# A change to a kernel

A Trainium2 kernel in Tile. Each change is traced through the code before it is run; then its result is given, and at the end why.

## The inputs

From the reference program:

~~~python
D_MODEL = 1024
BATCH = 1
SEQ = 256
DEPTH = 2
HEAD_DIM = 64
N_HEADS_TOTAL = D_MODEL // HEAD_DIM
N_HEADS_A = N_HEADS_TOTAL // 4
N_HEADS_B = N_HEADS_TOTAL // 4
N_HEADS_C = N_HEADS_TOTAL // 2
N_KV_C = N_HEADS_C // 4
N_IDX_HEADS = 4
IDX_DIM = HEAD_DIM
TOPK_MAX = 256
WINDOW = 128
BLOCK = 128
ROPE_THETA = 10000.0
NORM_EPS = 1e-6
MIX_WIDTH = N_HEADS_TOTAL * HEAD_DIM
D_FF = -(-8 * D_MODEL // (3 * 256)) * 256
_COLS = (N_HEADS_A * HEAD_DIM, HEAD_DIM, HEAD_DIM,
         N_IDX_HEADS * IDX_DIM, IDX_DIM, N_IDX_HEADS,
         N_HEADS_B * HEAD_DIM, N_HEADS_B * HEAD_DIM, N_HEADS_B * HEAD_DIM,
         N_HEADS_C * HEAD_DIM, N_KV_C * HEAD_DIM, N_KV_C * HEAD_DIM)
IN_COLS = sum(_COLS)
CTX_LEN = 256
GRID_W = 64
EPS = 1e-6
A_HEADS = 4
A_QK = 128
A_V = 256
A_WIDTH = A_HEADS * A_V
A_CHUNK = 64
F_BIAS_LO = 3.0
F_BIAS_HI = 6.0
B_HEADS = 8
B_QK = 64
B_V = 128
B_WIDTH = B_HEADS * B_V
B_QBLOCK = 128
ROPE_AXIS_DIM = B_QK // 2
C_GROUPS = 4
N_BRANCH = 3
def setup_inputs(seed=0):
    out = dict(first_inputs(seed))
    for name, value in second_inputs(seed + 1).items():
        if name != "x":
            out[name + "_2"] = value
    return out
def setup_inputs(seed=0):
    import zlib
    import numpy as np
    out = dict(_drawn_inputs(seed))
    spreads = {}
    factors = {'ln1': 3.11,
     'ln2': 6.24,
     'qn_a': 8.0,
     'kn_a': 8.0,
     'qn_c': 8.0,
     'kn_c': 8.0,
     'sinks': 8.0,
     'g_out': 5.735,
     'norm_w_2': 8.0,
     'b_ada_2': 3.649,
     'a_norm_w_2': 8.0,
     'q_norm_w_2': 8.0,
     'k_norm_w_2': 8.0,
     'lambda_q1_2': 8.0,
     'lambda_k1_2': 8.0,
     'lambda_q2_2': 6.339,
     'lambda_k2_2': 8.0,
     'subln_w_2': 8.0}
    for name, (base, spread) in spreads.items():
        noise = np.random.default_rng([zlib.crc32(name.encode()), seed]).standard_normal(out[name].shape)
        drawn = base * np.exp(spread * noise) if base else spread * noise
        out[name] = jnp.asarray(drawn.astype(out[name].dtype))
    for name, factor in factors.items():
        out[name] = (out[name] * factor).astype(out[name].dtype)
    return out
~~~

## The kernel

This version passes the check below. Parts that the changes do not touch are left out, as marked.

~~~python
import math
from contextlib import ExitStack
import concourse.bass as bass
import concourse.tile as tile
from concourse import mybir
F32 = mybir.dt.float32
F32R = mybir.dt.float32r
I32 = mybir.dt.int32
AF = mybir.ActivationFunctionType
ALU = mybir.AluOpType
AX = mybir.AxisListType
PSUM = bass.MemoryType.PSUM
# ... lines 13 to 15 left out
L = 256
T2 = 2 * L
DEPTH = 2
KC = D // 128
WB = 256
D_FF = 2816
FC = D_FF // 128
EPS = 1e-6
QA, KA, VA, QI, KI, WI, QB, VB = 0, 256, 320, 384, 640, 704, 708, 1220
# ... lines 25 to 43 left out
class Pipe:
# ... lines 45 to 49 left out
    def add(self, gen, after=(), group=None, limit=0):
        it = Pipe.Item(gen, list(after), group, limit)
        self.waiting.append(it)
        return it
    def advance(self, it):
        try:
            it.due = self.t + (next(it.gen) or 1)
        except StopIteration:
            it.done = True
            self.live.remove(it)
    def step(self, starts=1, only=None):
        self.t += 1
        for it in list(self.live):
            if it.due <= self.t and (only is None or it in only):
                self.advance(it)
        for it in list(self.waiting):
            if starts >= 1 and (only is None or it in only) and all(a.done for a in it.after) and (
                    it.group is None or sum(i.group == it.group for i in self.live) < it.limit):
                starts -= 1
                self.waiting.remove(it)
                self.live.append(it)
                self.advance(it)
        return starts
    def needed(self, items):
        todo, out = list(items), []
        while todo:
            it = todo.pop()
            if it.done or it in out:
                continue
            out.append(it)
            todo += it.after
            if it.group is not None:
                todo += [i for i in self.live if i.group == it.group]
        return out
class Norm:
    pass
class Program:
    def __init__(self, tc, stack, args, out, order=None, upto=None):
        self.tc, self.nc, self.a, self.out, self.stack, self.upto = tc, tc.nc, args, out, stack, upto
        self.dry = order is None
# ... lines 90 to 95 stand in the diff
        self.blk = {}
        self.consumed = set()
        self.split_done = set()
    def pool(self, name, side="left"):
        return self.tc.tile_pool(name=name, bufs=1, side=side, reuse_waits="tile")
    def ps(self, tag):
        return self.psum.tile([128, 512], F32, name="ps_" + tag, tag="ps_" + tag, bufs=self.banks[tag])
    def load_const(self, name, pool):
        src = self.a[name]
        t = pool.tile(list(src.shape), F32, name=name)
        self.nc.scalar.dma_start(t, src)
        return t
    def fetch(self, j):
        kind, kch, pieces = self.order[j]
        bufs = self.wbufs[0]
        i = j - bufs
        if i >= 0 and i not in (self.consumed if self.order[i][0] == "g" else self.split_done):
# ... lines 113 to 115 left out
        v = t[:, :kch * n].rearrange("p (k c) -> p k c", k=kch)
        o = 0
        for name, l, r, c, w in pieces:
            src = self.a[name][l][r:r + 128 * kch, c:c + w]
            self.nc.sync.dma_start(v[:, :, o:o + w], src.rearrange("(k p) c -> p k c", p=128))
# ... lines 121 to 123 left out
    def split_half(self, force=False):
        while self.ns < self.nd and self.order[self.ns][0] == "g":
# ... lines 126 to 129 left out
        w = [i for i in range(j) if self.order[i][0] == "w"]
# ... lines 131 to 133 left out
        kch = self.order[j][1]
        n = sum(p[4] for p in self.order[j][2])
        if self.half == 0:
            for i, nm in ((1, "whi"), (2, "wlo")):
                t = self.wp.tile([128, KC * WB], F32R, name=nm, tag=nm, bufs=self.wbufs[1])
                self.blk[j][i] = t[:, :kch * n].rearrange("p (k c) -> p k c", k=kch)
        k0, k1 = ((0, (kch + 1) // 2), ((kch + 1) // 2, kch))[self.half]
        hi, lo = self.blk[j][1], self.blk[j][2]
        if k1 > k0:
            self.nc.scalar.copy(hi[:, k0:k1], raw[:, k0:k1])
            self.nc.vector.tensor_tensor(lo[:, k0:k1], raw[:, k0:k1], hi[:, k0:k1].bitcast(F32), op=ALU.subtract)
# ... lines 145 to 150 left out
    def ahead(self):
        if self.dry:
            return
        while self.nd < len(self.order) and self.fetch(self.nd):
            self.nd += 1
    def take(self, pieces, kch=KC):
        spec = ("w", kch, tuple(pieces))
        if self.dry:
            self.order.append(spec)
            return Nothing(), Nothing()
        j = self.nt
        assert self.order[j] == spec, (self.order[j], spec)
        self.ahead()
        while j not in self.split_done:
            assert self.split_half(), j
            self.ahead()
        self.nt += 1
        self.cur = j
        return self.blk[j][1], self.blk[j][2]
    def drop(self, back=0):
        if not self.dry:
            w = [i for i in range(self.nt) if self.order[i][0] == "w"]
            self.consumed.add(w[-1 - back])
            self.ahead()
    def take_g(self, name, l, r, c, n):
        spec = ("g", 1, ((name, l, r, c, n),))
        if self.dry:
            self.order.append(spec)
            return Nothing()
        j = self.nt
        assert self.order[j] == spec, (self.order[j], spec)
        self.ahead()
        assert self.nd > j
        self.nt += 1
        self.consumed.add(j)
        return self.blk[j][0][:, 0]
    def tick(self):
# ... lines 188 to 193 stand in the diff
        n = 0
        while True:
            need = self.pipe.needed(items if items is not None else self.pipe.live + self.pipe.waiting)
            if not need:
                return
            self.pipe.step(starts, need)
            if not self.dry:
                self.split_half()
                self.ahead()
            n += 1
            if fill and n % fill == 0:
                self.fill()
    def split(self, src, hi, lo, act=True):
        if act:
            self.nc.scalar.copy(hi, src)
# ... lines 209 to 226 stand in the diff
                 KC)
        self.tick()
    def transposes(self, ps, blocks):
        for o, src in blocks:
            self.nc.tensor.transpose(ps[:, o:o + 128], src, self.ident)
    def rsqrt(self, v, y, t, e=None):
        e = e or self.nc.vector
        e.tensor_scalar(y.bitcast(I32), v.bitcast(I32), -0.5, float(0x5F3759DF), op0=ALU.mult, op1=ALU.add)
        for _ in range(3):
            if e is self.nc.vector:
                e.scalar_tensor_tensor(t, y, -0.5, y, op0=ALU.mult, op1=ALU.mult)
                e.tensor_tensor(t, t, v, op=ALU.mult)
                e.scalar_tensor_tensor(y, t, 1.5, y, op0=ALU.add, op1=ALU.mult)
            else:
                e.tensor_tensor(t, y, y, op=ALU.mult)
                e.tensor_tensor(t, t, v, op=ALU.mult)
                e.tensor_scalar(t, t, -0.5, 1.5, op0=ALU.mult, op1=ALU.add)
                e.tensor_tensor(y, y, t, op=ALU.mult)
    def norm_begin(self, pool, A, xa=None, tag=""):
        n = Norm()
        n.pool, n.A, n.tag = pool, A, tag
        n.xa = pool.tile([128, KC, L], F32, name="xa" + tag) if xa is None else xa
# ... lines 249 to 251 left out
    def norm_chunk(self, n, xt, k):
        nc = self.nc
        sq = n.acc if k == 0 else n.pool.tile([128, L], F32, name="sq" + n.tag, bufs=3)
        nc.scalar.activation(out=sq, in_=xt[:, k], func=AF.Square)
        if 0 < k < KC - 2:
            nc.gpsimd.tensor_tensor(n.acc, n.acc, sq, op=ALU.add)
        elif k:
            n.last.append(sq)
        if n.A is not None:
            nc.scalar.activation(out=n.xa[:, k], in_=xt[:, k], func=AF.Copy, scale=n.A[:, k:k + 1])
    def norm_scale(self, n, xt, A):
        n.A = A
        for k in range(KC):
            self.nc.scalar.activation(out=n.xa[:, k], in_=xt[:, k], func=AF.Copy, scale=A[:, k:k + 1])
    def norm_rstd(self, n):
        nc = self.nc
        ps = self.ps("s")[:, :L]
# ... lines 269 to 272 left out
        nc.scalar.activation(out=y, in_=ps, func=AF.Ln, bias=self.eps)
        nc.scalar.activation(out=y, in_=y, func=AF.Exp, scale=-0.5)
        nc.vector.scalar_tensor_tensor(t, y, -0.5, y, op0=ALU.mult, op1=ALU.mult)
        nc.vector.scalar_tensor_tensor(t, ps, EPS, t, op0=ALU.add, op1=ALU.mult)
        nc.vector.scalar_tensor_tensor(y, t, 1.5, y, op0=ALU.add, op1=ALU.mult)
        n.y = y
    def norm_apply(self, n, sh, hi, lo, o=0):
        nc = self.nc
        hi, lo = hi[:, :, o:o + L], lo[:, :, o:o + L]
# ... lines 282 to 284 left out
        for k in range(KC):
            nc.scalar.activation(out=hi[:, k], in_=n.xa[:, k], func=AF.Identity, bias=sh[:, k:k + 1])
            nc.vector.scalar_tensor_tensor(lo[:, k], n.xa[:, k], sh[:, k:k + 1], hi[:, k].bitcast(F32), op0=ALU.add,
                                           op1=ALU.subtract)
    def conditioning(self):
# ... lines 290 to 292 left out
        nc.scalar.activation(out=th, in_=c, func=AF.Tanh, scale=0.5)
# ... lines 294 to 296 left out
        nc.vector.tensor_scalar(self.c1, th[:, 0, :, None].to_broadcast([128, KC, 32]), 0.5, None, op0=ALU.mult)
        for s in range(2):
            nc.vector.tensor_scalar(self.c2[:, :, 16 * s:16 * s + 16],
                                    th[:, 1 + s, :, None].to_broadcast([128, KC, 16]), 0.5, None, op0=ALU.mult)
    def gemv(self, name, l, g, tw, act, outs):
        nc = self.nc
        q = tw // 128
        ps = self.ps("g")
        for k in range(KC):
# ... lines 306 to 309 left out
            if k < KC - 1:
                yield
        sb = self.pg.tile([128, 512], F32, name="gsb")
        nc.scalar.copy(sb[:, :tw], ps[:, :tw])
        yield
        pt = self.ps("t")
        self.transposes(pt, [(i * 128, sb[:, i * 128:(i + 1) * 128]) for i in range(q)])
        v = pt[:, :q * 128].rearrange("p (q j m) -> p j q m", q=q, j=4)
# ... lines 318 to 320 left out
        yield
    def mod_gemv(self, l, g):
        s = slice(16 * g, 16 * g + 16)
        return self.gemv("w_mod", l, g, 512, self.c1, [(0, self.bmod[:, l, s], self.mod[l][:, s])])
    def ada_gemv(self, l, g):
        s = slice(12 * g, 12 * g + 12)
        return self.gemv("w_ada_2", l, g, 384, self.c2, [(0, self.bada[:, l, s], self.ada[l][0][:, s]),
                                                         (16, self.bada[:, l, s], self.ada[l][1][:, s])])
    def fill(self, n=1):
        for _ in range(n):
            while self.pending:
                try:
                    next(self.pending[0])
# ... lines 334 to 341 stand in the diff
        self.nc.vector.scalar_tensor_tensor(A, sc, 1.0, ln, op0=ALU.add, op1=ALU.mult)
        return A
    def tables(self, l):
        nc, a = self.nc, self.a
        rows = self.pc1.tile([128, ROWS1], F32, name="rows1")
        nc.gpsimd.dma_start(rows, a["rows1"][l:l + 1].to_broadcast([128, ROWS1]))
        cosf, sins = self.rope1[:, 0], self.rope1[:, 1]
        tabs = {"i": (cosf, sins)}
        for i, nm in enumerate(("qa", "ka", "qc", "kc")):
            g = rows[:, 64 * i:64 * i + 64]
            t = self.pc1.tile([128, 2, 2, 64], F32, name="tab_" + nm)
            nc.gpsimd.tensor_tensor(t[:, 0], cosf, g[:, None, :].to_broadcast([128, 2, 64]), op=ALU.mult)
            nc.gpsimd.tensor_tensor(t[:, 1, :, :32], sins[:, :, :32],
                                    g[:, None, 32:].to_broadcast([128, 2, 32]), op=ALU.mult)
            nc.gpsimd.tensor_tensor(t[:, 1, :, 32:], sins[:, :, 32:],
# ... lines 357 to 372 stand in the diff
        nc = self.nc
        pa, pipe = self.pa, self.pipe
        tabs, sinks = self.tabs[l]
        mk = self.masks
        causal = lambda i: mk[:, 2:4].rearrange("p a b -> p (a b)")[:, L - 128 * (i + 1):]
        band = lambda i: mk[:, 0:2].rearrange("p a b -> p (a b)")[:, L - 128 * (i + 1):]
        PA = pa.tile([128, 2, 708], F32, name="PA")
        PC = pa.tile([128, 2, 1024], F32, name="PC")
        qkbT = pa.tile([128, 4, L], F32, name="qkbT")
        kk = pa.tile([128, 2, 2, 128], F32, name="kk")
        RC = pa.tile([128, 2, 5, 128], F32, name="RC")
        aT = pa.tile([128, 6, L], F32, name="aT")
        cT = pa.tile([128, 5, L], F32, name="cT")
        madd = pa.tile([128, 2, L], F32, name="madd")
        aB = pa.tile([128, 4, 384], F32, name="aB")
        O = pa.tile([128, 2, 16, 64], F32, name="O")
        ss = pa.tile([128, 2, 15], F32, name="ss")
        rs = pa.tile([128, 2, 15], F32, name="rs")
        st = pa.tile([128, 2, 15], F32, name="sst")
        l2 = pa.tile([128, 2, 16], F32, name="l2")
        nc.vector.memset(l2, EPS)
        def flat(t):
# ... lines 395 to 406 stand in the diff
                return kk[:, i, b // 5]
            c = 128 * b if b < 2 else QI + 128 * (b - 3)
            return PA[:, i, c:c + 128]
        def turn(R, dst, b0, n):
            ps = self.ps("t")
            self.transposes(ps, [(256 * b + 128 * i, R(b0 + b, i)) for b in range(n) for i in range(2)])
            nc.scalar.copy(dst[:, b0:b0 + n], ps[:, :n * L].rearrange("p (b t) -> p b t", b=n))
        def turns(R, dst, parts):
            for b0, n in parts:
                turn(R, dst, b0, n)
            yield
        def idx_score(i):
            n = 128 * (i + 1)
            sc = scratch()
            for e in range(2):
                ps = self.ps("s").rearrange("p (b s) -> p b s", b=2)
                for b in range(2):
                    nc.tensor.matmul(ps[:, b, :n], lhsT=aT[64 * e:64 * e + 64, 3 + b, 128 * i:128 * i + 128],
                                     rhs=aT[64 * e:64 * e + 64, 5, :n], start=True, stop=True)
                nc.scalar.activation(out=sc[:, e:4:2, :n], in_=ps[:, :, :n], func=AF.Relu)
            wi = pa.tile([128, 4], F32, name="wi", bufs=2)
            nc.vector.tensor_scalar(wi, PA[:, i, WI:WI + 4], 0.0625, None, op0=ALU.mult)
            yield
            w0 = pa.tile([128, L], F32, name="idx_w", bufs=2)[:, :n]
            nc.vector.scalar_tensor_tensor(w0, sc[:, 0, :n], wi[:, 0:1], causal(i), op0=ALU.mult, op1=ALU.add)
            for hh in range(1, 4):
                nc.vector.scalar_tensor_tensor(w0, sc[:, hh, :n], wi[:, hh:hh + 1], w0, op0=ALU.mult, op1=ALU.add)
            yield
            for r in range(8):
                m8 = pa.tile([128, 8], F32, name="m8", bufs=2)
                nc.vector.max(m8, w0)
                nc.vector.match_replace(w0, m8, w0, -3e38)
                if r % 2:
# ... lines 440 to 471 stand in the diff
            hs = slice(64 * half, 64 * half + 64)
            parts = [(s, L - 128 * s, slice(256 * s, 256 * s + L - 128 * s)) for s in range(2)]
            for s, n, o in parts:
                ps = self.ps("s")[:, :2 * n].rearrange("p (b t) -> p b t", b=2)
                for b in range(2):
                    nc.tensor.matmul(ps[:, b], lhsT=qkbT[hs, 2 + b, 128 * s:128 * s + 128],
                                     rhs=qkbT[hs, b, 128 * s:], start=True, stop=True)
                nc.scalar.copy(zs[:, :, o], ps)
            nc.scalar.activation(out=sp, in_=zs, func=AF.Abs)
            nc.scalar.activation(out=sp, in_=sp, func=AF.Exp, scale=-1.0)
            nc.scalar.activation(out=sp, in_=sp, func=AF.Ln, bias=1.0)
            yield
            nc.vector.scalar_tensor_tensor(sp, zs, 0.0, sp, op0=ALU.max, op1=ALU.add)
            for o in (0, 256):
                nc.vector.tensor_tensor(sp[:, :, o:o + 128], sp[:, :, o:o + 128],
                                        self.mask("lt")[:, None, :].to_broadcast([128, 2, 128]), op=ALU.mult)
                nc.gpsimd.tensor_tensor(zs[:, :, o:o + 128], zs[:, :, o:o + 128],
                                        self.mask("n_ge")[:, None, :].to_broadcast([128, 2, 128]), op=ALU.add)
            yield 2
            for s, n, o in parts:
# ... lines 492 to 498 left out
            nc.scalar.activation(out=aB[:, half:4:2], in_=zs, func=AF.Exp)
            yield
        def stick_out():
            for i in range(2):
                ps = self.ps("o")[:, :256].rearrange("p (h d) -> p h d", d=64)
                for hh in range(4):
                    nc.tensor.matmul(ps[:, hh], lhsT=aB[:, hh, 128 * i:128 * i + 128],
                                     rhs=PC[:, 0, 64 * hh:64 * hh + 64], start=True, stop=i == 0)
                    if i:
                        nc.tensor.matmul(ps[:, hh], lhsT=aB[:, hh, 256:384], rhs=PC[:, 1, 64 * hh:64 * hh + 64],
# ... lines 509 to 515 stand in the diff
            nm = pa.tile([128, 4], F32, name="nmax", bufs=3)
            ls = pa.tile([128, 4], F32, name="lsum", bufs=3)
            for e in range(2):
                ps = self.ps("s").rearrange("p (b s) -> p b s", b=2)[:, :, :n]
# ... lines 520 to 534 stand in the diff
                nc.vector.tensor_tensor(es, sink, nm, op=ALU.add)
                nc.scalar.activation(out=es, in_=es, func=AF.Exp)
                nc.vector.tensor_tensor(ls, ls, es, op=ALU.add)
            yield 2
            pT = scratch()
            for e in range(2):
                pt = self.ps("t")
                self.transposes(pt, [(256 * b + 128 * k, S[:, 2 * e + b, 128 * k:128 * k + 128])
                                     for b in range(2) for k in range(nk)])
                nc.scalar.copy(pT[:, 2 * e:2 * e + 2, :n], pt.rearrange("p (b t) -> p b t", b=2)[:, :, :n])
            o4, n4 = O[:, i, h0:h0 + 4], l2[:, i, h0:h0 + 4]
            if sink is None:
# ... lines 547 to 550 left out
            nc.vector.scalar_tensor_tensor(n4, lv, EPS, lv, op0=ALU.mult, op1=ALU.mult)
            yield
            po = self.ps("o")[:, :256].rearrange("p (h d) -> p h d", d=64)
            for hh in range(4):
                for k in range(nk):
                    nc.tensor.matmul(po[:, hh], lhsT=pT[:, hh, 128 * k:128 * k + 128], rhs=vs(k), start=k == 0,
                                     stop=k == nk - 1)
            nc.scalar.copy(o4, po.rearrange("p (e b) d -> p e b d", e=2))
            yield
# ... lines 560 to 570 stand in the diff
            w = c1 - c0
            for i in range(2):
# ... lines 573 to 586 stand in the diff
            for j in range(2):
                self.dense_t(ps[:, j * L:j * L + L], W, 128 * j, h, 0, L)
            self.drop()
# ... lines 590 to 628 stand in the diff
    def w_o(self, l, h, norm):
        nc = self.nc
        mod = self.mod[l]
        for b in range(4):
            W = self.take([("w_o", l, 0, 256 * b, 256)])
# ... lines 634 to 640 stand in the diff
            self.drop()
    def swiglu(self, l, h, begin):
        nc, pm = self.nc, self.pm
        mod = self.mod[l]
        ahi = pm.tile([128, FC, L], F32R, name="ahi")
        alo = pm.tile([128, FC, L], F32R, name="alo")
        for f in range(FC):
            W = self.take([("w_gate", l, 0, 128 * f, 128), ("w_up", l, 0, 128 * f, 128)])
            ps = self.ps("mm").rearrange("p (b t) -> p b t", b=2)
            for j in range(2):
                self.dense_t(ps[:, j], W, 128 * j, h, 0, L)
            self.drop()
            th = pm.tile([128, L], F32, name="th", bufs=2)
            nc.scalar.activation(out=th, in_=ps[:, 0], func=AF.Tanh, scale=0.5)
# ... lines 655 to 658 left out
            if f % 3:
                self.fill()
        norm = begin()
        for b in range(4):
            pss = [self.ps("mm")[:, :L] for j in range(2)]
            for k0 in range(0, FC, 8):
                kc = min(8, FC - k0)
                W = self.take([("w_down", l, 128 * k0, 256 * b, 256)], kc)
                for j in range(2):
                    self.dense_t(pss[j], W, 128 * j, (ahi, alo), 0, L, kch=kc, k0=k0, start=k0 == 0,
                                 stop=k0 + kc == FC)
                self.drop()
# ... lines 671 to 684 left out
    def a_gates(self, l, h, rows):
        nc, pa = self.nc, self.pA
# ... lines 687 to 694 left out
        W = self.take([("w_in_2", l, 0, AG, 16)])
        ps = self.ps("mm")
# ... lines 697 to 700 left out
        def work():
            pt = self.ps("t")
# ... lines 703 to 746 left out
    def a_items(self, l, g, qT, kT, v, gates, put):
        nc, pa, pipe = self.nc, self.pA, self.pipe
# ... lines 749 to 753 left out
        hh = pa.tile([128, 4 - t0, 256], F32, name="hA", bufs=2)
# ... lines 755 to 757 left out
        def keys():
            for d in range(2):
                pt = self.ps("t")
# ... lines 761 to 763 left out
        def tile_(T):
            nk = T2 if T >= 2 else L
            rng = [(0, 128 * (T + 1)), (0 if T != 1 else 128, nk)]
            S = self.ps("s")[:, :nk]
# ... lines 768 to 774 left out
            for d in (f, 1 - f):
                k0, k1 = rng[d]
                nc.vector.tensor_tensor_reduce(Md[d][:, k0:k1], cv[:, d, k0:k1], self.dirmask(d, T), 1.0,
                                               ntot[:, d, g:g + 1], ALU.add, ALU.min, mn[:, d:d + 1])
                nc.scalar.activation(out=Md[d][:, k0:k1], in_=Md[d][:, k0:k1], func=AF.Exp, scale=-1.0,
                                     bias=mn[:, d:d + 1])
            nc.vector.tensor_tensor(em, mn, rb[:, T, :, g], op=ALU.subtract)
            nc.scalar.activation(out=em, in_=em, func=AF.Exp)
            for d in (f, 1 - f):
                k0, k1 = rng[d]
# ... lines 785 to 789 left out
            k0, k1 = rng[1 - f]
# ... lines 791 to 795 left out
            pt = self.ps("t")
# ... lines 797 to 806 left out
        def out():
# ... lines 808 to 813 left out
            for j in range(2):
                pt = self.ps("t")
# ... lines 816 to 822 left out
        ts = [pipe.add(tile_(T), [k], "att", 3) for T in tiles]
        return pipe.add(out(), ts)
    def b_prep(self, l, i, n, xT, rows, tabs, rs):
# ... lines 826 to 828 left out
        ss = pb.tile([128, 4, 4], F32, name="ssB", bufs=2)
        rt = pb.tile([128, 4, 4], F32, name="rtB", bufs=2)
        for t in range(t0, 4, 2):
            sq = self.pS.tile([128, T2], F32, name="M1", bufs=2)
# ... lines 833 to 840 left out
        for t in (2, 3):
            x4 = n[:, t].rearrange("p (g b h d) -> p (g b) h d", g=4, b=2, h=2)
            tmp = self.pS.tile([128, T2], F32, name="M1", bufs=2)[:, :256].rearrange("p (g h d) -> p g h d", h=2, d=16)
# ... lines 844 to 858 left out
        for e in range(2):
            pt = self.ps("t")
# ... lines 861 to 866 left out
    def b_items(self, l, p, qT, kT, v, preps, sub, nlam, put, rq):
        nc, pb, pipe = self.nc, self.pB, self.pipe
# ... lines 869 to 872 left out
        so = pb.tile([128, 4, 2], F32, name="soB", bufs=2)
        l2 = pb.tile([128, 4, 2], F32, name="l2B", bufs=2)
        ro = pb.tile([128, 4, 2], F32, name="roB", bufs=2)
        rt = pb.tile([128, 4, 2], F32, name="roT")
        def tile_(T, e):
            nk = T2 if T >= 2 else L
            nm = pb.tile([128, 2], F32, name="nmB", bufs=3)
            ls = pb.tile([128, 2], F32, name="lsB", bufs=3)
            P = [self.pS.tile([128, T2], F32, name=f"M{m}", bufs=3 - m) for m in range(2)]
            S = []
# ... lines 883 to 890 left out
            for m in range(2):
                nc.scalar.activation(out=P[m][:, :nk], in_=S[m], func=AF.Exp, scale=rq[:, T, 2 * e + m:2 * e + m + 1],
                                     bias=nm[:, m:m + 1], accum_out=ls[:, m:m + 1])
# ... lines 894 to 899 left out
            pt = self.ps("t")
# ... lines 901 to 910 left out
        def out():
# ... lines 912 to 919 left out
            for e in range(2):
                pt = self.ps("t")
# ... lines 922 to 926 left out
        ts = [pipe.add(tile_(T, e), preps, "att", 3) for T in tiles for e in range(2)]
        return pipe.add(out(), ts)
    def natural2(self, W, h, tiles, dst, act=True):
# ... lines 930 to 932 left out
                ps = self.ps("mm")
# ... lines 934 to 936 left out
    def branch_c(self, l, h, pc, put):
# ... lines 938 to 945 left out
                ps = self.ps("mm")
# ... lines 947 to 958 left out
                    ps = self.ps("mm")
# ... lines 960 to 968 left out
        def cols(g, PQ):
            s0 = q0 // L
            for j in range(2):
                ps = self.ps("mm")[:, :T2 - q0]
# ... lines 973 to 999 left out
                ps = self.ps("mm")[:, :n]
# ... lines 1001 to 1018 left out
            pg = self.ps("mm")[:, :n]
# ... lines 1020 to 1022 left out
            po = self.ps("mm")[:, :n]
# ... lines 1024 to 1046 left out
                ps = self.ps("mm")[:, :L]
# ... lines 1048 to 1055 left out
    def tables2(self, l, lrows):
# ... lines 1057 to 1061 left out
        tabs = []
# ... lines 1063 to 1102 left out
    def second(self, l, xn, xpool, ctx_ready):
        nc, pipe, h = self.nc, self.pipe, self.h2
# ... lines 1105 to 1107 left out
        left, right = ExitStack(), ExitStack()
# ... lines 1109 to 1111 left out
        rows, tabs, nlam, sub = self.tables2(l, slot())
# ... lines 1113 to 1127 left out
        self.drain([ctx_ready])
# ... lines 1129 to 1133 left out
        self.rate = 1
# ... lines 1135 to 1148 left out
        def head_a(g):
            if g >= 2:
                self.drain([outs[g - 2]], starts=1)
# ... lines 1152 to 1158 left out
            ps = self.ps("mm")
            self.dense_t(ps[:, :n], W, 0, h, q0, T2)
            nc.scalar.copy(qT, ps[:, :n])
            ps = self.ps("mm")
# ... lines 1163 to 1166 left out
        def pair_b(p):
            if p >= 2:
                self.drain([bouts[p - 2]], starts=1)
            self.drain(preps, starts=1)
            preps.clear()
            xT, rs = [], []
            for i, c0 in ((0, BQ), (1, BK)):
# ... lines 1174 to 1179 left out
                rs.append(self.pB.tile([128, 4, 4], F32, name=f"rsB{i}", bufs=2))
# ... lines 1181 to 1193 left out
        self.drain(outs, starts=1)
        poolA.close()
        with self.pool("pC") as pc:
# ... lines 1197 to 1206 left out
            self.drain(bouts, starts=1)
            right.close()
        self.rate = 1
# ... lines 1210 to 1236 left out
    def run(self):
# ... lines 1238 to 1244 left out
        s1 = ExitStack()
        self.psum = s1.enter_context(tc.tile_pool(name="psum1", bufs=1, space=PSUM, reuse_waits="tile"))
        self.banks = {"mm": 2, "s": 2, "t": 2, "o": 1, "g": 1}
        self.pg = s1.enter_context(self.pool("pg"))
        self.ph = s1.enter_context(self.pool("ph"))
# ... lines 1250 to 1256 left out
        nc.vector.memset(self.eps, EPS)
        for nm in ("ident", "bmod_pk", "ln_pk", "bada_pk"):
            setattr(self, {"bmod_pk": "bmod", "ln_pk": "ln", "bada_pk": "bada"}.get(nm, nm),
                    self.load_const(nm, self.const))
# ... lines 1261 to 1264 left out
        self.tabs = [self.tables(0), None]
# ... lines 1266 to 1270 left out
        self.pending = [self.mod_gemv(0, 0)]
        self.fill(2)
        self.norm_rstd(n)
        self.fill_all()
        for l in range(DEPTH):
            mod = self.mod[l]
            self.norm_scale(n, self.x, self.gain(mod[:, 8:16], self.ln[:, l, 0:8], f"A1_{l}"))
            self.pending += [self.mod_gemv(l, 1), self.mod_gemv(l, 2)]
            if l:
                self.pending += [self.ada_gemv(0, 1)]
            h = self.parts()
            if l:
# ... lines 1283 to 1291 stand in the diff
            if upto == f"a{l}":
                break
            self.pending += [self.ada_gemv(1, 0), self.ada_gemv(1, 1)] if l else [self.mod_gemv(1, 0),
                                                                                  self.ada_gemv(0, 0)]
            self.norm_rstd(n)
            self.fill(4)
            h = self.parts()
# ... lines 1299 to 1307 left out
            else:
                self.tabs[1] = self.tables(1)
            def begin():
                if ctx_ready is not None:
                    self.drain([ctx_ready])
# ... lines 1313 to 1316 left out
            self.fill_all()
            if upto == f"m{l}":
                break
        if upto is not None and upto[0] != "s":
            r.close()
            p1.close()
            s1.close()
# ... lines 1324 to 1326 left out
        s1.close()
        self.psum = self.stack.enter_context(tc.tile_pool(name="psum2", bufs=1, space=PSUM, reuse_waits="tile"))
        self.banks = {"mm": 2, "s": 3, "t": 2, "o": 1}
# ... lines 1330 to 1333 left out
        if upto == "s0":
# ... lines 1335 to 1339 left out
def constants():
# ... lines 1341 to 1362 left out
    ar = (pos // 64).astype(f)[:, None] * inv
    ac = (pos % 64).astype(f)[:, None] * inv
    cc = np.concatenate([np.cos(ar), np.cos(ar), np.cos(ac), np.cos(ac)], 1)
# ... lines 1366 to 1369 left out
def layout(inp):
# ... lines 1371 to 1376 left out
    st = lambda rows: np.ascontiguousarray(np.stack(rows, 1))
# ... lines 1378 to 1403 left out
    data = layout(inputs)
# ... lines 1405 to 1416 left out
~~~

## The check

Each version is built for the chip and then run in the instruction-level simulator with its race detector on. The run must end, and the outputs must be finite and agree with the reference within bounds. A version can fail by a data race, a semaphore race, a deadlock, NaN or inf, wrong values, a read of memory that it has not written, or a refusal by the build. The simulator fills memory that was never written with NaN and refuses most reads of bytes that still belong to an earlier tile. Tile gives a tile its slot at its first write; tiles of one tag take their slots in the order in which the code first writes them, while other ready work may be reordered; a deadlock over slots is found when the kernel is built. The race detector takes semaphore waits and drains, with what follows from them, as order. Queue order serves between TensorE's matmuls and transposes, except in the row-tile case below; on another engine it does not order a compute instruction's write after an earlier compute instruction's read, whatever the distance. It also counts as data races, when nothing orders them, two engines on one PSUM bank and 32-partition quadrant, reads included; two matmuls from different row tiles of one tiling mode into one bank and quadrant; and two Pool instructions in which different Q7 cores both read or both write the same 16 partitions, the cores being counted from each operand's start partition. A wait on an engine's compute instruction covers its earlier compute instructions. Most reads of SBUF or PSUM bytes last written under another tensor's name are refused, padding included.

## Change 1, to the kernel above

~~~diff
--- before.py
+++ after.py
@@ -90,6 +90,7 @@
         self.order = [] if self.dry else order
         self.pipe = Pipe()
         self.rate, self.acc = 1, 0.0
+        self.every, self.nticks = 0, 0
         self.pending = []
         self.nd = self.ns = self.nt = 0
         self.half = 0
@@ -188,6 +189,9 @@
         if not self.dry:
             self.split_half()
             self.ahead()
+        self.nticks += 1
+        if self.every and self.nticks % self.every == 0:
+            self.fill()
         self.acc = min(self.acc, 0.9) + self.rate
         self.acc = self.pipe.step(self.acc)
     def drain(self, items=None, starts=4, fill=0):
@@ -209,18 +213,18 @@
         else:
             self.nc.vector.tensor_copy(hi, src)
         self.nc.vector.tensor_tensor(lo, src, hi.bitcast(F32), op=ALU.subtract)
-    def mm3(self, ps, lhs, rhs, lsl, rsl, kch, start=True, stop=True, ticks=()):
+    def mm3(self, ps, lhs, rhs, lsl, rsl, kch, start=True, stop=True, ticks=(), order=None):
         n = 0
-        for k in range(kch):
+        for k in order or range(kch):
             for i, j in ((0, 0), (0, 1), (1, 0)):
                 self.nc.tensor.matmul(ps, lhsT=lsl(lhs[i], k), rhs=rsl(rhs[j], k),
                                       start=start and n == 0, stop=stop and n == 3 * kch - 1)
                 n += 1
             if k in ticks:
                 self.tick()
-    def dense_t(self, ps, W, c0, h, s0, s1, kch=KC, k0=0, start=True, stop=True):
+    def dense_t(self, ps, W, c0, h, s0, s1, kch=KC, k0=0, start=True, stop=True, order=None):
         self.mm3(ps, W, h, lambda t, k: t[:, k, c0:c0 + 128], lambda t, k: t[:, k0 + k, s0:s1], kch,
-                 start=start, stop=stop, ticks=(3,) if s1 - s0 > L else ())
+                 start=start, stop=stop, ticks=(3,) if s1 - s0 > L else (), order=order)
         self.tick()
     def dense_n(self, ps, W, h, s0, c0=None, c1=None):
         self.mm3(ps, h, W, lambda t, k: t[:, k, s0:s0 + 128], lambda t, k: t[:, k] if c0 is None else t[:, k, c0:c1],
@@ -334,8 +338,8 @@
                     break
                 except StopIteration:
                     self.pending.pop(0)
-    def fill_all(self):
-        while self.pending:
+    def fill_all(self, left=0):
+        while len(self.pending) > left:
             self.fill()
     def gain(self, sc, ln, name):
         A = self.const.tile([128, KC], F32, name=name)
@@ -357,16 +361,14 @@
                                     g[:, None, :32].to_broadcast([128, 2, 32]), op=ALU.mult)
             tabs[nm] = (t[:, 0], t[:, 1])
         return tabs, rows[:, 256:264]
-    def rope(self, out, x, tab, heads, i):
-        nc = self.nc
-        tmp = self.pa.tile([128, 4, 64], F32, name="rope_t", bufs=2)[:, :heads]
+    def rope(self, e, out, x, tab, heads, i):
+        pool = e is self.nc.gpsimd
+        tmp = self.pa.tile([128, 4, 64], F32, name=f"rope_t{int(pool)}", bufs=2)[:, :heads]
         tcs, tsn = tab[0][:, i, None, :], tab[1][:, i, None, :]
-        nc.vector.tensor_tensor(tmp[:, :, :32], x[:, :, 32:], tsn[:, :, :32].to_broadcast([128, heads, 32]),
-                                op=ALU.mult)
-        nc.vector.tensor_tensor(tmp[:, :, 32:], x[:, :, :32], tsn[:, :, 32:].to_broadcast([128, heads, 32]),
-                                op=ALU.mult)
-        nc.vector.tensor_tensor(out, x, tcs.to_broadcast([128, heads, 64]), op=ALU.mult)
-        nc.vector.tensor_tensor(out, out, tmp, op=ALU.add)
+        e.tensor_tensor(tmp[:, :, :32], x[:, :, 32:], tsn[:, :, :32].to_broadcast([128, heads, 32]), op=ALU.mult)
+        e.tensor_tensor(tmp[:, :, 32:], x[:, :, :32], tsn[:, :, 32:].to_broadcast([128, heads, 32]), op=ALU.mult)
+        e.tensor_tensor(out, x, tcs.to_broadcast([128, heads, 64]), op=ALU.mult)
+        e.tensor_tensor(out, out, tmp, op=ALU.add)
     def mask(self, name):
         return self.masks[:, MASKS1.index(name)]
     def mixing(self, l, h):
@@ -395,12 +397,16 @@
             return t.rearrange("p h d -> p (h d)")
         def scratch():
             return pa.tile([128, 4, L], F32, name="S", bufs=6)
-        def idx_rope(i):
+        def ki_rope(i):
+            ki = kk[:, i, 1].rearrange("p (h d) -> p h d", d=64)
+            self.rope(nc.vector, ki[:, 0:1], PA[:, i, KI:KI + 64].rearrange("p (h d) -> p h d", d=64), tabs["i"], 1, i)
+            nc.gpsimd.tensor_copy(ki[:, 1:2], ki[:, 0:1])
+        def qi_rope(i):
             qi = PA[:, i, QI:QI + 256].rearrange("p (h d) -> p h d", d=64)
-            self.rope(qi, qi, tabs["i"], 4, i)
-            ki = kk[:, i, 1].rearrange("p (h d) -> p h d", d=64)
-            self.rope(ki[:, 0:1], PA[:, i, KI:KI + 64].rearrange("p (h d) -> p h d", d=64), tabs["i"], 1, i)
-            nc.gpsimd.tensor_copy(ki[:, 1:2], ki[:, 0:1])
+            self.rope(nc.vector, qi, qi, tabs["i"], 4, i)
+        def once(*todo):
+            for f, i in todo:
+                f(i)
             yield
         def blocks_a(b, i):
             if b in (2, 5):
@@ -440,32 +446,34 @@
                     yield
             nc.vector.tensor_scalar(madd[:, i, :n], w0, -2e38, NEG, op0=ALU.is_gt, op1=ALU.mult)
             nc.vector.tensor_tensor(madd[:, i, :n], madd[:, i, :n], causal(i), op=ALU.add)
-        def stats(lo, src, c0, n):
+        def stats(lo, src, c0, nq, nk):
+            n = nq + nk
             for i in range(2):
                 sq = scratch().rearrange("p a b -> p (a b)")[:, :64 * n]
                 nc.scalar.activation(out=sq, in_=src[:, i, c0:c0 + 64 * n], func=AF.Square)
                 nc.vector.tensor_reduce(ss[:, i, lo:lo + n], sq.rearrange("p (h d) -> p h d", d=64), axis=AX.X,
                                         op=ALU.add)
-            v = ss[:, :, lo:lo + n]
+            v = ss[:, :, lo:lo + nq]
+            nc.vector.tensor_scalar(v, v, 64 * EPS, None, op0=ALU.add)
+            v = ss[:, :, lo + nq:lo + n]
             nc.vector.tensor_scalar(v, v, 1.0 / 64, EPS, op0=ALU.mult, op1=ALU.add)
-            self.rsqrt(v, rs[:, :, lo:lo + n], st[:, :, lo:lo + n])
+            self.rsqrt(ss[:, :, lo:lo + n], rs[:, :, lo:lo + n], st[:, :, lo:lo + n], nc.gpsimd)
             yield
         def a_rope(i):
+            e = nc.gpsimd
             v = PA[:, i, 0:320].rearrange("p (h d) -> p h d", d=64)
-            nc.vector.tensor_tensor(v, v, rs[:, i, 0:5, None].to_broadcast([128, 5, 64]), op=ALU.mult)
-            self.rope(v[:, 0:4], v[:, 0:4], tabs["qa"], 4, i)
+            self.rope(e, v[:, 0:4], v[:, 0:4], tabs["qa"], 4, i)
+            e.tensor_tensor(v[:, 4], v[:, 4], rs[:, i, 4:5].to_broadcast([128, 64]), op=ALU.mult)
             ka = kk[:, i, 0].rearrange("p (h d) -> p h d", d=64)
-            self.rope(ka[:, 0:1], v[:, 4:5], tabs["ka"], 1, i)
-            nc.gpsimd.tensor_copy(ka[:, 1:2], ka[:, 0:1])
-            yield
+            self.rope(e, ka[:, 0:1], v[:, 4:5], tabs["ka"], 1, i)
+            e.tensor_copy(ka[:, 1:2], ka[:, 0:1])
         def c_rope(i):
+            e = nc.gpsimd
             v = PC[:, i, 256:896].rearrange("p (h d) -> p h d", d=64)
-            nc.vector.tensor_tensor(v, v, rs[:, i, 5:15, None].to_broadcast([128, 10, 64]), op=ALU.mult)
+            e.tensor_tensor(v[:, 8:10], v[:, 8:10], rs[:, i, 13:15, None].to_broadcast([128, 2, 64]), op=ALU.mult)
+            self.rope(e, RC[:, i, 4].rearrange("p (h d) -> p h d", d=64), v[:, 8:10], tabs["kc"], 2, i)
             for g in range(2):
-                self.rope(RC[:, i, 0:4, 64 * g:64 * g + 64], v[:, 4 * g:4 * g + 4], tabs["qc"], 4, i)
-            yield
-            self.rope(RC[:, i, 4].rearrange("p (h d) -> p h d", d=64), v[:, 8:10], tabs["kc"], 2, i)
-            yield
+                self.rope(e, RC[:, i, 0:4, 64 * g:64 * g + 64], v[:, 4 * g:4 * g + 4], tabs["qc"], 4, i)
         def stick(half):
             zs = pa.tile([128, 2, 384], F32, name="zB", bufs=2)
             sp = pa.tile([128, 2, 384], F32, name="eB", bufs=2)
@@ -509,7 +517,7 @@
                                          start=False, stop=True)
                 nc.scalar.copy(O[:, i, 4:8], ps)
             yield
-        def attend(i, qk, addend, vs, h0, sink):
+        def attend(i, qk, addend, vs, h0, rq, sink):
             nk = i + 1
             n = 128 * nk
             S = scratch()
@@ -520,15 +528,16 @@
                 for b in range(2):
                     q, k = qk(e, b)
                     nc.tensor.matmul(ps[:, b], lhsT=q, rhs=k, start=True, stop=True)
-                nc.vector.scalar_tensor_tensor(S[:, 2 * e:2 * e + 2, :n], ps, 0.125,
-                                               addend[:, None, :].to_broadcast([128, 2, n]),
-                                               op0=ALU.mult, op1=ALU.add)
-            nc.vector.tensor_reduce(nm, S[:, :, :n], axis=AX.X, op=ALU.max)
+                nc.vector.tensor_tensor(S[:, 2 * e:2 * e + 2, :n], ps, addend[:, None, :].to_broadcast([128, 2, n]),
+                                        op=ALU.add)
+            nc.vector.tensor_reduce(nm, S[:, :, :n], axis=AX.X, op=ALU.max, negate=True)
+            nc.vector.tensor_tensor(nm.rearrange("p (e b) -> p e b", e=2), nm.rearrange("p (e b) -> p e b", e=2), rq,
+                                    op=ALU.mult)
             if sink is not None:
-                nc.vector.tensor_tensor(nm, nm, sink, op=ALU.max)
-            nc.vector.tensor_scalar(nm, nm, -1.0, None, op0=ALU.mult)
+                nc.vector.scalar_tensor_tensor(nm, sink, -1.0, nm, op0=ALU.mult, op1=ALU.min)
             for hh in range(4):
-                nc.scalar.activation(out=S[:, hh, :n], in_=S[:, hh, :n], func=AF.Exp, bias=nm[:, hh:hh + 1],
+                nc.scalar.activation(out=S[:, hh, :n], in_=S[:, hh, :n], func=AF.Exp,
+                                     scale=rq[:, hh // 2, hh % 2:hh % 2 + 1], bias=nm[:, hh:hh + 1],
                                      accum_out=ls[:, hh:hh + 1])
             if sink is not None:
                 es = pa.tile([128, 4], F32, name="esink", bufs=2)
@@ -560,11 +569,32 @@
         def attend_c(i, g):
             s = slice(64 * g, 64 * g + 64)
             return attend(i, lambda e, b: (cT[s, 2 * e + b, 128 * i:128 * i + 128], cT[s, 4, :128 * (i + 1)]), band(i),
-                          lambda k: PC[:, k, 896 + 64 * g:960 + 64 * g], 8 + 4 * g, sinks[:, 4 * g:4 * g + 4])
+                          lambda k: PC[:, k, 896 + 64 * g:960 + 64 * g], 8 + 4 * g,
+                          rs[:, i, 5 + 4 * g:9 + 4 * g].rearrange("p (e b) -> p e b", e=2), sinks[:, 4 * g:4 * g + 4])
         def attend_a(i):
             return attend(i, lambda e, b: (aT[64 * e:64 * e + 64, b, 128 * i:128 * i + 128],
                                            aT[64 * e:64 * e + 64, 2, :128 * (i + 1)]), madd[:, i, :128 * (i + 1)],
-                          lambda k: PA[:, k, VA:VA + 64], 0, None)
+                          lambda k: PA[:, k, VA:VA + 64], 0, rs[:, i, 0:4].rearrange("p (b e) -> p e b", e=2), None)
+        def finish(h0, n):
+            w = slice(h0, h0 + n)
+            for i in range(2):
+                sq = scratch().rearrange("p a (b d) -> p (a b) d", d=64)[:, :n]
+                nc.scalar.activation(out=sq, in_=O[:, i, w], func=AF.Square)
+                nc.vector.tensor_reduce(so[:, i, w], sq, axis=AX.X, op=ALU.add)
+            nc.vector.scalar_tensor_tensor(so[:, :, w], so[:, :, w], 1.0 / 64, l2[:, :, w], op0=ALU.mult, op1=ALU.add)
+            self.rsqrt(so[:, :, w], ro[:, :, w], to[:, :, w])
+            for i in range(2):
+                nc.vector.tensor_tensor(O[:, i, w], O[:, i, w], ro[:, i, w, None].to_broadcast([128, n, 64]),
+                                        op=ALU.mult)
+            yield 2
+            for c in range(h0 // 2, (h0 + n) // 2):
+                pt = self.ps("t")
+                self.transposes(pt, [(128 * i, flat(O[:, i, 2 * c:2 * c + 2])) for i in range(2)])
+                nc.scalar.activation(out=ohi[:, c], in_=pt[:, :L], func=AF.Copy, scale=gout[:, c:c + 1])
+                nc.vector.scalar_tensor_tensor(olo[:, c], pt[:, :L], gout[:, c:c + 1], ohi[:, c].bitcast(F32),
+                                               op0=ALU.mult, op1=ALU.subtract)
+                if c % 2:
+                    yield
         def natural(dst, d0, c0, c1):
             W = self.take([("w_in", l, 0, c0, c1 - c0)])
             ps = self.ps("mm")
@@ -573,14 +603,28 @@
                 self.dense_n(ps[:, i * 256:i * 256 + w], W, h, 128 * i)
             self.drop()
             nc.scalar.copy(dst[:, :, d0:d0 + w], ps.rearrange("p (i c) -> p i c", i=2)[:, :, :w])
+        W = self.take([("w_in", l, 0, KA, 128), ("w_in", l, 0, KI, 128)])
+        ps = self.ps("mm").rearrange("p (i c) -> p i c", i=2)
+        for i in range(2):
+            self.dense_n(ps[:, i], W, h, 128 * i)
+        self.drop()
+        nc.scalar.copy(PA[:, :, KI:KI + 68], ps[:, :, 128:196])
+        nc.scalar.copy(PA[:, :, KA:KA + 128], ps[:, :, 0:128])
+        ir = [pipe.add(once((ki_rope, 0), (ki_rope, 1)))]
         natural(PA, QI, QI, KI)
-        natural(PA, KI, KI, QB)
-        ir = [pipe.add(idx_rope(i)) for i in range(2)]
+        ir += [pipe.add(once((qi_rope, i))) for i in (1, 0)]
         it = pipe.add(turns(blocks_a, aT, [(5, 1), (3, 2)]), ir)
+        isc = [pipe.add(idx_score(i), [it]) for i in (1, 0)]
+        natural(PC, 768, VB + 768, VB + 1024)
+        natural(PC, 256, VB + 256, VB + 512)
+        natural(PC, 512, VB + 512, VB + 768)
+        sc = pipe.add(stats(5, PC, 256, 8, 2))
+        cr = [pipe.add(once((c_rope, i)), [sc]) for i in range(2)]
         natural(PA, 0, 0, 256)
-        isc = [pipe.add(idx_score(i), [it]) for i in (1, 0)]
-        natural(PA, 256, 256, QI)
-        sa = pipe.add(stats(0, PA, 0, 5))
+        sa = pipe.add(stats(0, PA, 0, 4, 1))
+        ar = [pipe.add(once((a_rope, i)), [sa]) for i in range(2)]
+        ct = pipe.add(turns(lambda b, i: RC[:, i, b], cT, [(4, 1), (0, 2), (2, 2)]), cr)
+        cc = [pipe.add(attend_c(i, g), [ct], "att", 3) for i in (1, 0) for g in range(2)]
         for b in range(2):
             W = self.take([("w_in", l, 0, QB + 256 * b, 256)])
             ps = self.ps("mm")
@@ -590,39 +634,20 @@
             nc.scalar.activation(out=qkbT[:, 2 * b:2 * b + 2], in_=ps.rearrange("p (j t) -> p j t", j=2), func=AF.Copy,
                                  scale=1.0 if b else 0.125)
         sb = [pipe.add(stick(half)) for half in range(2)]
-        ar = [pipe.add(a_rope(i), [sa]) for i in range(2)]
         at = pipe.add(turns(blocks_a, aT, [(2, 1), (0, 2)]), ar)
-        natural(PC, 768, VB + 768, VB + 1024)
-        natural(PC, 256, VB + 256, VB + 512)
-        natural(PC, 512, VB + 512, VB + 768)
-        sc = pipe.add(stats(5, PC, 256, 10))
-        cr = [pipe.add(c_rope(i), [sc]) for i in range(2)]
-        ct = pipe.add(turns(lambda b, i: RC[:, i, b], cT, [(4, 1), (0, 2), (2, 2)]), cr)
-        cc = [pipe.add(attend_c(i, g), [ct], "att", 3) for i in (1, 0) for g in range(2)]
+        aa = [pipe.add(attend_a(i), [isc[1 - i], at], "att", 3) for i in (1, 0)]
         natural(PC, 0, VB, VB + 256)
-        pipe.add(stick_out(), sb)
-        aa = [pipe.add(attend_a(i), [isc[1 - i], at], "att", 3) for i in (1, 0)]
-        self.drain(starts=2, fill=1)
+        ohi, olo = self.parts()
+        gout = self.ln[:, l, 16:24]
         so = pa.tile([128, 2, 16], F32, name="so")
         ro = pa.tile([128, 2, 16], F32, name="ro")
         to = pa.tile([128, 2, 16], F32, name="to")
-        for i in range(2):
-            sq = scratch().rearrange("p a (b d) -> p (a b) d", d=64)
-            nc.scalar.activation(out=sq, in_=O[:, i], func=AF.Square)
-            nc.vector.tensor_reduce(so[:, i], sq, axis=AX.X, op=ALU.add)
-        nc.vector.scalar_tensor_tensor(so, so, 1.0 / 64, l2, op0=ALU.mult, op1=ALU.add)
-        self.rsqrt(so, ro, to)
-        for i in range(2):
-            nc.vector.tensor_tensor(O[:, i], O[:, i], ro[:, i, :, None].to_broadcast([128, 16, 64]), op=ALU.mult)
-        ohi, olo = self.parts()
-        gout = self.ln[:, l, 16:24]
-        for c in range(KC):
-            pt = self.ps("t")
-            self.transposes(pt, [(128 * i, flat(O[:, i, 2 * c:2 * c + 2])) for i in range(2)])
-            nc.scalar.activation(out=ohi[:, c], in_=pt[:, :L], func=AF.Copy, scale=gout[:, c:c + 1])
-            nc.vector.scalar_tensor_tensor(olo[:, c], pt[:, :L], gout[:, c:c + 1], ohi[:, c].bitcast(F32),
-                                           op0=ALU.mult, op1=ALU.subtract)
-        self.fill_all()
+        b_out = pipe.add(stick_out(), sb)
+        pipe.add(finish(8, 8), cc)
+        pipe.add(finish(0, 4), aa)
+        pipe.add(finish(4, 4), [b_out])
+        self.drain(starts=1, fill=1)
+        self.fill_all(1 if l else 0)
         return ohi, olo
     def parts(self):
         return (self.ph.tile([128, KC, L], F32R, name="hhi"), self.ph.tile([128, KC, L], F32R, name="hlo"))
@@ -634,7 +659,7 @@
             for j in range(2):
                 c = 2 * b + j
                 ps = self.ps("mm")[:, :L]
-                self.dense_t(ps, W, 128 * j, h, 0, L)
+                self.dense_t(ps, W, 128 * j, h, 0, L, order=(4, 5, 6, 7, 0, 1, 2, 3))
                 nc.vector.scalar_tensor_tensor(self.x[:, c], ps, mod[:, 16 + c:17 + c], self.x[:, c],
                                                op0=ALU.mult, op1=ALU.add)
                 self.norm_chunk(norm, self.x, c)
@@ -1283,9 +1308,10 @@
                 self.norm_rstd(n)
             self.norm_apply(n, mod[:, 0:8], *h)
             r.close()
-            self.rate = 1
+            self.rate, self.every = 1, 2
             with self.pool("pa") as self.pa:
                 h = self.mixing(l, h)
+            self.every = 0
             pn = r.enter_context(self.pool("pn", "right"))
             n = self.norm_begin(pn, self.gain(mod[:, 32:40], self.ln[:, l, 8:16], f"A2_{l}"))
             self.w_o(l, h, n)
~~~

### Trace

1. The diff in order.
   - `__init__` adds `every` and `nticks`. `tick` calls `fill()` every second tick while `every` is 2.
   - `mm3` and `dense_t` take `order`, and `w_o` passes (4..7, 0..3).
   - `fill_all(left)` may leave generators in `pending`.
   - `rope` takes an engine and has tags `rope_t0`/`rope_t1`.
   - `idx_rope` becomes `ki_rope`, `qi_rope` and `once`.
   - `stats` splits queries from keys and runs `rsqrt` on Pool. `a_rope` and `c_rope` move to Pool and scale only keys.
   - `attend` gets `rq`, a negated maximum and a scaled Exp.
   - `finish` replaces the tail. Projections are reordered, with a two-piece take of KA and KI.
   - `run` sets `every` to 2 around `mixing`.

2. Fill inside `tick`. `dense_n` ticks between `take` and `drop`, so a gemv may call `take_g` while a weight block is held. Can `assert self.nd > j` fail? With j = nt, `fetch(j')` for j' <= j asks that item j'-bufs be consumed or split. Every item below nt was taken: `take` loops until `j` is in `split_done`, and `take_g` adds to `consumed`. The fetch therefore reaches j. `drop` picks the last "w" below nt, so a "g" taken in between does not shift it. `nticks` counts in the dry run too, so the recorded order equals the real one.

3. PSUM during a fill. gemv accumulates in `ps_g`, which has its own bank. Its last part takes a `t` bank and drains it before yielding. The `mm` tile is in another bank, so its written-bits survive.

4. `order` in `mm3`. `start` is tested on n == 0 and `stop` on n == 23, both counters rather than k. For k = 4 first, start falls on its first product, and k = 3 last closes the group. Eight distinct chunks are visited, so the sum is complete.

5. First take. Two 128-wide pieces give n = 256 = WB. `ps` is seen as [128, 2, 256], and token block i fills half i. The second half's start clears the bits of a finished group only. The copies put columns 128:196 into PA[640:708] and 0:128 into PA[256:384]. With `natural` filling 384:640 and 0:256, all 708 columns are written before their readers. The Ki ropes are added after their copy, `qi_rope` after the QI copy, and `idx_score` reads WI at 704:708, already copied.

6. Rope on Pool. Operands are PA, PC, RC, kk, the tables and `rope_t1`, all in SBUF and starting at partition 0, so each core stays on its own 16 partitions. That matters because the Trainium skill, on the GPSIMD engine, says consecutive Pool instructions are no barrier between cores. In place, tmp is computed from both halves of x before `out = x * cos`, and the add comes last. In `a_rope`, v[:, 4] is [128, 64] against a [128, 64] broadcast. In `c_rope`, v[:, 8:10] meets rs 13:15.

7. `stats`. For C: lo 5, nq 8, nk 2. Queries are 5:13 and get +64·EPS, keys are 13:15 and get /64 + EPS. The square root of (sum + 64·EPS) is 8 times sqrt(mean + EPS), so query rs holds rstd/8, which replaces the removed 0.125. For A: queries 0:4, key 4. The square tile holds 1024 values and needs 640. The Pool branch of `rsqrt` uses only `tensor_tensor` and `tensor_scalar` on SBUF. Its Newton step y·(1.5 - 0.5·v·y²) matches the Vector one.

8. Head mapping of `rq`. C: RC block j holds head 4g+j, and `qk(e, b)` reads block 2e+b, so S[2e+b] needs rs[5+4g+2e+b]; "(e b)" gives it, the last being index 12. A: block b, half e is head 2b+e; "(b e) -> p e b" gives rq[e, b] = rs[2b+e]. Exp uses `rq[:, hh // 2, hh % 2]`, matching hh = 2e+b.

9. Softmax algebra. nm = -max(S)·rq, with rq positive. With a sink, min(-sink, nm) is the negated maximum. Exp(rq·S + nm) equals the old value, since rope is linear and rs is one number per token and head. The mask is multiplied by rq as well. NEG is in a left-out line, but `idx_score` separates it from -3e38 by the threshold -2e38, and each row keeps its diagonal, so the maximum is real. The DVE add has one PSUM input, which is legal. Whether `negate` is accepted is not decided by printed text.

10. Slots of `S`, six. An attend holds S until its transposes, and pT until `po`. Three attends with one in its middle stage hold 4. Two `idx_score` scratches make 6. In another order, three held, two idx and one transient square also make 6. `finish` uses its square within one step, and each finish waits for its producers. Does any moment need a seventh? None found, since the transient uses are sequential.

11. `ohi, olo` reuse `ph`, one buffer each. Their first write is in `finish`, which starts in the final drain. The last read of the incoming `h` is in `natural(PC, 0, ...)`, traced earlier, so release does not depend on later code. `finish(8, 8)` writes chunks 4..7, `finish(0, 4)` writes 0, 1 and `finish(4, 4)` writes 2, 3. Together all eight are written, after `cc`, `aa` and `b_out`. `l2` was memset whole, so heads 4:8 read EPS. `so`, `ro` and `to` are disjoint per item.

12. Dependencies of the moved items. `stick_out` is added after PC[0:256] is copied and waits on both sticks. `attend_a(i)` waits on isc[1 - i], and isc is [score 1, score 0], so the index is right. The drain has no circular `after`.

13. `fill_all(1 if l else 0)`. At l = 1 pending is mod 1, mod 2, ada(0,1). Both mod gemvs finish, so mod[16:48] is ready for `w_o` and `gain`. ada(0,1) may stay partly done, its `g` bank open, until `fill(4)`, the `swiglu` fills and the final `fill_all`, all before `s1.close()`. Could a context item read ada[0][:, 12:24] earlier? Lines 1299 to 1307 are left out and decide that. `swiglu` calls `fill()` on two of every three f.

14. Space. One new tag, `rope_t1`, adds 2 x 1024 bytes. The total cannot be formed.

15. Weighing. No fault follows from the printed lines. The riskiest new access is the deferred ada(0,1) result against the unseen context work. Next are the query scales in `attend`, closed by the "(b e) -> p e b" view. The forecast is a pass, with some doubt left for space and the unseen lines.

Verdict before the run: it passes the check (chance of passing: 80 in 100).

### Result

The version passed the check.

## Why change 1 passed

A near version read memory that it had not written, or went out of bounds:

~~~text
RuntimeError: Attempt to read data for sbuf tensor mod0_105 (id: 19) accessed memory that's uninitialized
~~~

From that version to this one:

~~~diff
--- before.py
+++ after.py
@@ -91,4 +91,5 @@
         self.pipe = Pipe()
         self.rate, self.acc = 1, 0.0
+        self.every, self.nticks = 0, 0
         self.pending = []
         self.nd = self.ns = self.nt = 0
@@ -189,4 +190,7 @@
             self.split_half()
             self.ahead()
+        self.nticks += 1
+        if self.every and self.nticks % self.every == 0:
+            self.fill()
         self.acc = min(self.acc, 0.9) + self.rate
         self.acc = self.pipe.step(self.acc)
@@ -335,6 +339,6 @@
                 except StopIteration:
                     self.pending.pop(0)
-    def fill_all(self):
-        while self.pending:
+    def fill_all(self, left=0):
+        while len(self.pending) > left:
             self.fill()
     def gain(self, sc, ln, name):
@@ -644,4 +648,5 @@
         pipe.add(finish(4, 4), [b_out])
         self.drain(starts=1, fill=1)
+        self.fill_all(1 if l else 0)
         return ohi, olo
     def parts(self):
@@ -1304,7 +1309,8 @@
             self.norm_apply(n, mod[:, 0:8], *h)
             r.close()
-            self.rate = 1
+            self.rate, self.every = 1, 2
             with self.pool("pa") as self.pa:
                 h = self.mixing(l, h)
+            self.every = 0
             pn = r.enter_context(self.pool("pn", "right"))
             n = self.norm_begin(pn, self.gain(mod[:, 32:40], self.ln[:, l, 8:16], f"A2_{l}"))
~~~

The place most easily broken is the read of `mod` after `mixing`. `run` queues `self.mod_gemv(l, 1), self.mod_gemv(l, 2)`, which fill `mod` columns 16:32 and 32:48. Just after `mixing`, `gain(mod[:, 32:40], ...)` and `w_o` (`mod[:, 16 + c:17 + c]`) read them.

A gemv issues its instructions only when `fill` resumes it. It yields 7 times in the k loop, once after the copy to `gsb` and once at its end, so two gemvs need 18 resumptions. Here Tile makes a read wait only for writes already traced, so a read of `mod` traced before the write finds unwritten bytes.

The near version drained with `self.drain(starts=1, fill=1)` but had no `fill_all` after it. Its message names `mod0_105`, the layer 0 modulation; the reader is likely `gain` or `w_o`, since the message names no instruction. Its drain therefore gave too few resumptions for layer 0.

In the passing version `self.fill_all(1 if l else 0)` empties `pending` at layer 0. At layer 1 it leaves only the last entry, `ada_gemv(0, 1)`, so both mod gemvs end first. The fills in `tick` spread the work but alone do not finish both mod gemvs. The kernel before the change was protected by its own `self.fill_all()` at the end of `mixing`. The rule on unwritten reads comes from the check's text and the message.

On a chip. No chip run of this version is shown, and a pass in the simulator leaves that open.

The trace in hindsight. The forecast was right. Step 13 decided it by tracing `fill_all(1 if l else 0)` to `mod[16:48]`, but it worked only "At l = 1". The near version failed on `mod0`, where `left` is 0 and both queued gemvs must finish.

Step 9 is false in "each row keeps its diagonal". In branch A, 8 rounds of 8 keep the 64 highest scores, so a later row may drop its diagonal. It still keeps some allowed key, so the maximum stays real.

Steps 3, 9, 13 and 14 touched left-out lines or unknown builder behaviour. The pass settles, for the build and the simulator, the space, `negate=True` and the deferred `ada_gemv(0, 1)`.

To carry over. When a change alters how often deferred generators are resumed or removes their final flush, count the resumptions for every layer and check that each column is written before the first code that reads it.
